# DiT block with adaLN, differential attention, gated MLP and product-key experts

A Trainium2 kernel in Tile, and a series of changes to it. Each change is traced through the code, then its result is given.

The kernel computes adaLN modulation rows into `mods`, normalises and modulates `x` and the context, projects them to keys, values, queries and gMLP inputs, and runs gMLP, differential attention and the output projection. A product-key top-16 search then selects experts, and the loop over 16 groups of 8 rows accumulates their output in `acc`. Most weights stream through `rawp`, are split into high and low F32R halves in `splp`, and each such product is three matmuls accumulated in PSUM; the adaLN weights are multiplied unsplit. Large activations rotate through seven 16 KiB slots of tag `big`, while scratch comes from `work_a` and, after `phase.close()`, from `work_b`. The scheduler derives the waits from each tile's accesses, and slots of a tag pass on when their earlier tile is released.

## The inputs

The reference program's inputs, by name, type and shape:

~~~text
x: float32 [1, 256, 2048]
c: float32 [1, 2048]
ctx: float32 [1, 256, 2048]
c_ctx: float32 [2048]
w_ada: float32 [1, 2048, 12288]
b_ada: float32 [1, 12288]
norm1_g: float32 [1, 2048]
norm2_g: float32 [1, 2048]
w_in: float32 [1, 2048, 5120]
gmlp_ln_g: float32 [1, 1024]
gmlp_ws: float32 [1, 8, 128, 128]
gmlp_bs: float32 [1, 8, 128]
q_norm_g: float32 [1, 64]
k_norm_g: float32 [1, 64]
lambda_q1: float32 [1, 64]
lambda_k1: float32 [1, 64]
lambda_q2: float32 [1, 64]
lambda_k2: float32 [1, 64]
subln_g: float32 [1, 128]
w_out: float32 [1, 2048, 2048]
peer_wq: float32 [1, 2048, 2048]
peer_keys: float32 [1, 8, 2, 128, 128]
peer_u: float32 [1, 16384, 2048]
peer_v: float32 [1, 16384, 2048]
~~~

## The kernel

This version passes the check below.

~~~python
from contextlib import ExitStack
import numpy as np
import concourse.bass as bass
import concourse.tile as tile
from concourse import mybir
from concourse.masks import make_identity
from concourse._compat import with_exitstack
F32 = mybir.dt.float32
F32R = mybir.dt.float32r
U32 = mybir.dt.uint32
AF = mybir.ActivationFunctionType
ALU = mybir.AluOpType
AX = mybir.AxisListType
PSUM = bass.MemoryType.PSUM
DRAM = bass.MemoryType.DRAM
P = 128
D = 2048
KT = D // P
T = 256
TT = T // P
H = 8
DQ = 64
EPS = 1e-6
LAM0 = 0.2
NE = 128
TOPK = 16
NEG = -3.0e38
NG = 8
LAG = 24
@with_exitstack
def dit_block(ctx: ExitStack, tc: tile.TileContext, xT, ctxT, cT, wada, bada, n1g, n2g, bg2,
              wkvq, wu, lng, wsT, gbs, qg, kg, lams, slg, rope, wout, wq, keysT, ut, vt, out):
    nc = tc.nc
    mm = nc.tensor.matmul
    V, S, G = nc.vector, nc.scalar, nc.gpsimd
    const = ctx.enter_context(tc.tile_pool(name="const", bufs=1))
    bigp = ctx.enter_context(tc.tile_pool(name="bigp", bufs=7))
    rawp = ctx.enter_context(tc.tile_pool(name="rawp", bufs=3))
    splp = ctx.enter_context(tc.tile_pool(name="splp", bufs=3))
    small = ctx.enter_context(tc.tile_pool(name="small", bufs=8))
    psz = ctx.enter_context(tc.tile_pool(name="psz", bufs=4, space=PSUM))
    psm = ctx.enter_context(tc.tile_pool(name="psm", bufs=2, space=PSUM))
    psn = ctx.enter_context(tc.tile_pool(name="psn", bufs=2, space=PSUM))
    dram = ctx.enter_context(tc.tile_pool(name="dram", bufs=8, space=DRAM))
    phase = ExitStack()
    work = phase.enter_context(tc.tile_pool(name="work_a", bufs=9))
    def big(shape, dt=F32):
        return bigp.tile(shape, dt, tag="big", name="big")
    def w2(shape, dt=F32):
        return work.tile(shape, dt, tag="w2", name="w2")
    def z512():
        return psz.tile([P, 512], F32, tag="z", name="z")
    def m512():
        return psm.tile([P, 512], F32, tag="m", name="m")
    def n512():
        return psn.tile([P, 512], F32, tag="n", name="n")
    def load(src):
        r = rawp.tile([P, 2048], F32, tag="raw", name="raw")
        nc.sync.dma_start(r, src)
        return r
    def split(raw, half):
        s = raw[:, half * 1024:(half + 1) * 1024]
        hi = splp.tile([P, 1024], F32R, tag="hi", name="hi")
        lo = splp.tile([P, 1024], F32R, tag="lo", name="lo")
        S.copy(hi, s)
        V.tensor_sub(lo, s, hi)
        return hi, lo
    def mm3(ps, ah, al, bh, bl, first, last):
        mm(ps, ah, bh, start=first, stop=False)
        mm(ps, ah, bl, start=False, stop=False)
        mm(ps, al, bh, start=False, stop=last)
    ct = const.tile([P, KT, 2], F32, name="ct")
    nc.scalar.dma_start(ct, cT)
    ctxs = big([P, KT, T])
    xs = big([P, KT, T])
    ident = const.tile([P, P], F32, name="ident")
    make_identity(nc, ident)
    ones_d = const.tile([P, P], F32, name="ones_d")
    G.memset(ones_d, 1.0 / D)
    ones_v = const.tile([P, P], F32, name="ones_v")
    G.memset(ones_v, 1.0 / P)
    iota = const.tile([P, P], F32, name="iota")
    G.iota(iota, pattern=[[1, P]], base=0, channel_multiplier=0, allow_small_or_imprecise_dtypes=True)
    eps = const.tile([P, 1], F32, name="eps")
    G.memset(eps, EPS)
    cs = const.tile([P, KT, 32], F32, name="cs")
    G.memset(cs, 0.0)
    S.activation(cs[:, :, 0:2], ct, AF.Silu)
    ba = const.tile([P, 6, KT], F32, name="ba")
    nc.scalar.dma_start(ba, bada)
    g1n = const.tile([P, KT], F32, name="g1n")
    nc.scalar.dma_start(g1n, n1g)
    g2n = const.tile([P, KT], F32, name="g2n")
    nc.scalar.dma_start(g2n, n2g)
    mods = const.tile([P, 7, KT], F32, name="mods")
    g2s = const.tile([P, 512], F32, name="g2s")
    def adaln(m, rows):
        acc = n512()
        for k in range(KT):
            r = load(wada[m, k])
            for j in range(4):
                mm(acc[32 * j:32 * j + 32, :], cs[:, k, :], r[:, j * 512:(j + 1) * 512],
                   start=(k == 0), stop=(k == KT - 1))
            yield
        if m == 5:
            V.tensor_copy(g2s, acc)
            return None
        sb = w2([P, 512])
        V.tensor_copy(sb, acc)
        tp = m512()
        for q in range(4):
            nc.tensor.transpose(tp[:, q * P:(q + 1) * P], sb[:, q * P:(q + 1) * P], ident)
        tv = tp.rearrange("p (q j r) -> p q j r", q=4, r=32)
        for i, row in enumerate(rows):
            V.tensor_tensor(mods[:, row, :].rearrange("p (j q) -> p q j", q=4), tv[:, :, :, i],
                            ba[:, m, :].rearrange("p (j q) -> p q j", q=4), op=ALU.add)
        return None
    def drain(gen):
        try:
            while True:
                next(gen)
        except StopIteration as e:
            return e.value
    def rms_rows(src, rb, ones):
        ps = n512()
        for k4 in range(KT // 4):
            sq = w2([P, 2, T]), w2([P, 2, T])
            for i in range(2):
                S.activation(sq[i], src[:, 4 * k4 + 2 * i:4 * k4 + 2 * i + 2, :], AF.Square)
            for kk in range(4):
                k = 4 * k4 + kk
                mm(ps[:, :T], ones, sq[kk // 2][:, kk % 2, :], start=(k == 0), stop=(k == KT - 1))
        finish_rms(rb, ps[:, :T])
    def finish_rms(rb, ps):
        sd = w2([P, T])
        S.activation(sd, ps, AF.Sqrt, bias=eps)
        V.reciprocal(rb, sd)
    def modulated(k, src, rb, gs, sh, hh, hl):
        t = work.tile([P, T], F32, tag="w1", name="w1", bufs=3)
        V.scalar_tensor_tensor(t, src[:, k, :], gs[:, k:k + 1], rb, op0=ALU.mult, op1=ALU.mult)
        S.activation(hh[:, k, :], t, AF.Identity, bias=sh[:, k:k + 1])
        V.scalar_tensor_tensor(hl[:, k, :], t, sh[:, k:k + 1], hh[:, k, :], op0=ALU.add, op1=ALU.subtract)
    drain(adaln(0, (0, 5)))
    nc.scalar.dma_start(xs, xT)
    nc.scalar.dma_start(ctxs, ctxT)
    gen1 = adaln(1, (1, 6))
    for _ in range(4):
        next(gen1)
    lg_sb = const.tile([P, 8], F32, name="lg_sb")
    nc.scalar.dma_start(lg_sb, lng)
    sl_sb = const.tile([P, 1], F32, name="sl_sb")
    nc.scalar.dma_start(sl_sb, slg)
    sl8 = const.tile([P, 1], F32, name="sl8")
    V.tensor_scalar(sl8, sl_sb, 1.0 - LAM0, None, op0=ALU.mult)
    gq_sb = const.tile([P, DQ], F32, name="gq_sb")
    nc.scalar.dma_start(gq_sb, qg.to_broadcast([P, DQ]))
    gk_sb = const.tile([P, DQ], F32, name="gk_sb")
    nc.scalar.dma_start(gk_sb, kg.to_broadcast([P, DQ]))
    lm_sb = const.tile([P, 4, DQ], F32, name="lm_sb")
    nc.scalar.dma_start(lm_sb, lams.to_broadcast([P, 4 * DQ]).rearrange("p (a d) -> p a d", d=DQ))
    rp = const.tile([P, TT, 2, 32], F32, name="rp")
    nc.scalar.dma_start(rp, rope)
    rtab = {}
    for nm, g in (("q", gq_sb), ("k", gk_sb)):
        for i in range(2):
            tb = const.tile([P, TT, 2, 32], F32, name=f"tb{nm}{i}")
            for t in range(TT):
                V.tensor_tensor(tb[:, t], g.rearrange("p (a d) -> p a d", a=2),
                                rp[:, t, i:i + 1, :].to_broadcast([P, 2, 32]), op=ALU.mult)
            rtab[nm, i] = tb
    lsum = const.tile([P, 2], F32, name="lsum")
    ljunk = const.tile([P, 2, DQ], F32, name="ljunk")
    V.tensor_tensor(ljunk, lm_sb.rearrange("p (a b) d -> p a b d", b=2)[:, :, 0, :],
                    lm_sb.rearrange("p (a b) d -> p a b d", b=2)[:, :, 1, :], op=ALU.mult)
    V.tensor_reduce(lsum, ljunk, axis=AX.X, op=ALU.add)
    rx = w2([P, T])
    rms_rows(xs, rx, ones_d)
    for _ in range(6):
        next(gen1)
    rc = w2([P, T])
    rms_rows(ctxs, rc, ones_d)
    drain(gen1)
    gs1 = const.tile([P, KT], F32, name="gs1")
    V.scalar_tensor_tensor(gs1, mods[:, 1, :], 1.0, g1n, op0=ALU.add, op1=ALU.mult)
    gsc = const.tile([P, KT], F32, name="gsc")
    V.scalar_tensor_tensor(gsc, mods[:, 6, :], 1.0, g1n, op0=ALU.add, op1=ALU.mult)
    hch, hcl = big([P, KT, T], F32R), big([P, KT, T], F32R)
    hxh, hxl = big([P, KT, T], F32R), big([P, KT, T], F32R)
    for k in range(KT):
        modulated(k, ctxs, rc, gsc, mods[:, 5, :], hch, hcl)
        modulated(k, xs, rx, gs1, mods[:, 0, :], hxh, hxl)
    ada = {2: adaln(2, (2,)), 3: adaln(3, (3,)), 4: adaln(4, (4,)), 5: adaln(5, (5,))}
    ada_order = [2, 3, 4, 5]
    def fill(n=1):
        while n and ada_order:
            try:
                next(ada[ada_order[0]])
                n -= 1
            except StopIteration:
                ada_order.pop(0)
    toks = {0: (hch, hcl, 0), 1: (hch, hcl, 1), 2: (hxh, hxl, 0), 3: (hxh, hxl, 1)}
    def tok_chunk(c, tl):
        ps = {t: z512() for t in tl}
        for kg4 in range(4):
            raw = load(wkvq[c, kg4])
            for half in range(2):
                hi, lo = split(raw, half)
                for kk in range(2):
                    k = 4 * kg4 + 2 * half + kk
                    wh, wl = hi[:, kk * 512:(kk + 1) * 512], lo[:, kk * 512:(kk + 1) * 512]
                    for t in tl:
                        hh, hl, tt = toks[t]
                        sl = slice(tt * P, (tt + 1) * P)
                        mm3(ps[t], hh[:, k, sl], hl[:, k, sl], wh, wl, k == 0, k == KT - 1)
            fill()
        return ps
    def qk_post(ps, t, nm, dst, hh0, pos):
        zs = w2([P, 8, DQ])
        S.copy(zs.rearrange("p a d -> p (a d)"), ps)
        sq = w2([P, 8, DQ])
        V.tensor_mul(sq, zs, zs)
        ms = small.tile([P, 8], F32, tag="s8", name="s8")
        V.tensor_reduce(ms, sq, axis=AX.X, op=ALU.add)
        sd = small.tile([P, 8], F32, tag="s8", name="s8")
        S.activation(sd, ms, AF.Sqrt, bias=eps, scale=1.0 / DQ)
        rs = small.tile([P, 8], F32, tag="s8", name="s8")
        V.reciprocal(rs, sd)
        zn = w2([P, 8, DQ])
        V.tensor_tensor(zn, zs, rs[:, :, None].to_broadcast([P, 8, DQ]), op=ALU.mult)
        kr = w2([P, 8, DQ])
        if t < 2:
            V.tensor_tensor(kr, zn, gk_sb[:, None, :].to_broadcast([P, 8, DQ]), op=ALU.mult)
        else:
            a = rtab[nm, 0][:, t - 2].rearrange("p a d -> p (a d)")[:, None, :].to_broadcast([P, 8, DQ])
            b = rtab[nm, 1][:, t - 2].rearrange("p a d -> p (a d)")[:, None, :].to_broadcast([P, 8, DQ])
            p1 = w2([P, 8, DQ])
            p2 = w2([P, 8, DQ])
            V.tensor_tensor(p1, zn, a, op=ALU.mult)
            G.tensor_tensor(p2, zn, b, op=ALU.mult)
            V.tensor_tensor(kr[:, :, 0:32], p1[:, :, 0:32], p2[:, :, 32:64], op=ALU.subtract)
            V.tensor_tensor(kr[:, :, 32:64], p1[:, :, 32:64], p2[:, :, 0:32], op=ALU.add)
        tp = m512()
        krf = kr.rearrange("p a d -> p (a d)")
        for i in range(4):
            nc.tensor.transpose(tp[:, i * P:(i + 1) * P], krf[:, i * P:(i + 1) * P], ident)
        S.copy(dst[:, hh0:hh0 + 4, pos * P:(pos + 1) * P], tp.rearrange("p (h t) -> p h t", h=4))
    kTt = big([P, H, 512])
    for c in range(2):
        ps = tok_chunk(c, (0, 1, 2, 3))
        for t in range(4):
            qk_post(ps[t], t, "k", kTt, 4 * c, t)
    vtok = big([P, 4, 1024])
    for c in range(2):
        ps = tok_chunk(2 + c, (0, 1, 2, 3))
        for t in range(4):
            (V.tensor_copy if t % 2 else S.copy)(vtok[:, t, c * 512:(c + 1) * 512], ps[t])
    qv = big([P, 4096])
    qTt = qv[:, 0:2048].rearrange("p (h t) -> p h t", h=H)
    va = qv[:, 2048:4096].rearrange("p (t n) -> p t n", t=TT)
    for c in range(2):
        ps = tok_chunk(4 + c, (2, 3))
        for t in range(2, 4):
            qk_post(ps[t], t, "q", qTt, 4 * c, t - 2)
    for c in range(2):
        ps = tok_chunk(6 + c, (2, 3))
        for t in range(2, 4):
            S.activation(va[:, t - 2, c * 512:(c + 1) * 512], ps[t], AF.Gelu)
    ugb = big([P, 4096])
    ugt = ugb[:, 0:2048].rearrange("p (g t) -> p g t", g=8)
    ws_sb = ugb[:, 2048:3072].rearrange("p (g q) -> p g q", q=P)
    nc.scalar.dma_start(ws_sb, wsT)
    bs_sb = ugb[:, 3072:4096].rearrange("p (g q) -> p g q", q=P)
    nc.scalar.dma_start(bs_sb, gbs.to_broadcast([P, 8 * P]).rearrange("p (g q) -> p g q", q=P))
    def feat_chunk(src, ah, al, evac):
        raw = load(src)
        ps = z512()
        for half in range(2):
            hi, lo = split(raw, half)
            for kk in range(8):
                k = 8 * half + kk
                wh, wl = hi[:, kk * P:(kk + 1) * P], lo[:, kk * P:(kk + 1) * P]
                mm3(ps[:, :T], wh, wl, ah[:, k, :], al[:, k, :], k == 0, k == KT - 1)
        evac(ps[:, :T])
    for j in range(8):
        feat_chunk(wu[j], hxh, hxl, lambda ps: S.activation(ugt[:, j, :], ps, AF.Gelu))
        if j % 2:
            fill()
    mixh, mixl = big([P, KT, T], F32R), big([P, KT, T], F32R)
    for t in range(TT):
        vv = va[:, t].rearrange("p (g c) -> p g c", c=P)
        mu = small.tile([P, 8], F32, tag="s8", name="s8")
        V.tensor_reduce(mu, vv, axis=AX.X, op=ALU.add)
        m2 = small.tile([P, 8], F32, tag="s8", name="s8")
        V.tensor_scalar(m2, mu, 1.0 / P, None, op0=ALU.mult)
        V.tensor_tensor(vv, vv, m2[:, :, None].to_broadcast([P, 8, P]), op=ALU.subtract)
        ms = small.tile([P, 8], F32, tag="s8", name="s8")
        for i in range(2):
            sq = w2([P, 4, P])
            S.activation(sq, vv[:, 4 * i:4 * i + 4, :], AF.Square)
            V.tensor_reduce(ms[:, 4 * i:4 * i + 4], sq, axis=AX.X, op=ALU.add)
        sd = small.tile([P, 8], F32, tag="s8", name="s8")
        S.activation(sd, ms, AF.Sqrt, bias=eps, scale=1.0 / P)
        rs = small.tile([P, 8], F32, tag="s8", name="s8")
        V.reciprocal(rs, sd)
        V.tensor_tensor(vv, vv, rs[:, :, None].to_broadcast([P, 8, P]), op=ALU.mult)
        for g4 in range(2):
            ps = m512()
            for gi in range(4):
                g = 4 * g4 + gi
                mm(ps[:, gi * P:(gi + 1) * P], vv[:, g, :], ws_sb[:, g, :], start=True, stop=True)
            a1 = w2([P, 4, P])
            for gi in range(4):
                g = 4 * g4 + gi
                V.scalar_tensor_tensor(a1[:, gi, :], ps[:, gi * P:(gi + 1) * P], lg_sb[:, g:g + 1],
                                       bs_sb[:, g, :], op0=ALU.mult, op1=ALU.add)
            a2 = w2([P, 4, P])
            sl = slice(t * P, (t + 1) * P)
            V.tensor_tensor(a2, a1, ugt[:, 4 * g4:4 * g4 + 4, sl], op=ALU.mult)
            S.copy(mixh[:, 4 * g4:4 * g4 + 4, sl], a2)
            V.tensor_tensor(mixl[:, 4 * g4:4 * g4 + 4, sl], a2, mixh[:, 4 * g4:4 * g4 + 4, sl],
                            op=ALU.subtract)
    lexp = const.tile([P, 2], F32, name="lexp")
    S.activation(lexp, lsum, AF.Exp)
    nlam = const.tile([P, 1], F32, name="nlam")
    V.tensor_sub(nlam, lexp[:, 1:2], lexp[:, 0:1])
    V.tensor_scalar(nlam, nlam, -LAM0, None, op0=ALU.add)
    attn_o = {}
    def attend(h):
        aT = [w2([P, 2, T]) for _ in range(2)]
        for t in range(TT):
            pr, zz = [], []
            for c in range(2):
                sp = z512()
                mm(sp, qTt[c * DQ:(c + 1) * DQ, h, t * P:(t + 1) * P], kTt[c * DQ:(c + 1) * DQ, h, :],
                   start=True, stop=True)
                mx = small.tile([P, 1], F32, tag="s1", name="s1")
                V.tensor_reduce(mx, sp, axis=AX.X, op=ALU.max)
                nm = small.tile([P, 1], F32, tag="s1", name="s1")
                V.tensor_scalar(nm, mx, -DQ ** -0.5, None, op0=ALU.mult)
                p = w2([P, 512])
                zt = small.tile([P, 1], F32, tag="s1", name="s1")
                S.activation(p, sp, AF.Exp, bias=nm, scale=DQ ** -0.5, accum_out=zt)
                rz = small.tile([P, 1], F32, tag="s1", name="s1")
                V.reciprocal(rz, zt)
                pr.append(p)
                zz.append(rz)
            V.tensor_scalar(pr[1], pr[1], zz[1], nlam, op0=ALU.mult, op1=ALU.mult)
            V.scalar_tensor_tensor(pr[0], pr[0], zz[0], pr[1], op0=ALU.mult, op1=ALU.add)
            tp = m512()
            for kc in range(4):
                nc.tensor.transpose(tp[:, kc * P:(kc + 1) * P], pr[0][:, kc * P:(kc + 1) * P], ident)
            for i in range(2):
                S.copy(aT[i][:, :, t * P:(t + 1) * P],
                       tp.rearrange("p (k q) -> p k q", k=4)[:, 2 * i:2 * i + 2, :])
        op = z512()
        for kc in range(4):
            mm(op[:, :T], vtok[:, kc, h * P:(h + 1) * P], aT[kc // 2][:, kc % 2, :], start=(kc == 0),
               stop=(kc == 3))
        V.tensor_copy(attn_o[h], op[:, :T])
    osb = big([P, H, T])
    for h in range(H):
        attn_o[h] = osb[:, h, :]
        attend(h)
        fill(2)
    for h in range(H):
        sq = work.tile([P, T], F32, tag="w1", name="w1", bufs=3)
        S.activation(sq, osb[:, h, :], AF.Square)
        ps = m512()
        mm(ps[:, :T], ones_v, sq, start=True, stop=True)
        sd = work.tile([P, T], F32, tag="w1", name="w1", bufs=3)
        S.activation(sd, ps[:, :T], AF.Sqrt, bias=eps)
        rs = work.tile([P, T], F32, tag="w1", name="w1", bufs=3)
        V.reciprocal(rs, sd)
        V.scalar_tensor_tensor(osb[:, h, :], osb[:, h, :], sl8, rs, op0=ALU.mult, op1=ALU.mult)
        S.copy(mixh[:, 8 + h, :], osb[:, h, :])
        V.tensor_sub(mixl[:, 8 + h, :], osb[:, h, :], mixh[:, 8 + h, :])
        fill(1)
    while ada_order and ada_order[0] < 5:
        fill(1)
    rms2 = n512()
    pend = []
    def flush_sq(last):
        k, sq = pend.pop(0)
        mm(rms2[:, :T], ones_d, sq, start=(k == 0), stop=last)
    for j in range(KT):
        def evac(ps):
            V.scalar_tensor_tensor(xs[:, j, :], ps, mods[:, 2, j:j + 1], xs[:, j, :], op0=ALU.mult, op1=ALU.add)
            sq = work.tile([P, T], F32, tag="w1", name="w1", bufs=3)
            S.activation(sq, xs[:, j, :], AF.Square)
            pend.append((j, sq))
        feat_chunk(wout[j], mixh, mixl, evac)
        if len(pend) > 1:
            flush_sq(False)
    flush_sq(True)
    r2 = w2([P, T])
    finish_rms(r2, rms2[:, :T])
    while ada_order:
        fill(1)
    gs2 = const.tile([P, KT], F32, name="gs2")
    V.scalar_tensor_tensor(gs2, mods[:, 4, :], 1.0, g2n, op0=ALU.add, op1=ALU.mult)
    h2h, h2l = big([P, KT, T], F32R), big([P, KT, T], F32R)
    for k in range(KT):
        modulated(k, xs, r2, gs2, mods[:, 3, :], h2h, h2l)
    xtok = big([P, TT, D])
    for t in range(TT):
        for k4 in range(4):
            tp = m512()
            for kk in range(4):
                nc.tensor.transpose(tp[:, kk * P:(kk + 1) * P], xs[:, 4 * k4 + kk, t * P:(t + 1) * P], ident)
            S.copy(xtok[:, t, k4 * 512:(k4 + 1) * 512], tp)
    phase.close()
    work = phase.enter_context(tc.tile_pool(name="work_b", bufs=2))
    kt_tk = big([P, 4096])
    tk2 = big([P, 2048])
    keys = kt_tk[:, 0:2048].rearrange("p (j n) -> p j n", n=NE)
    nc.scalar.dma_start(keys, keysT)
    tkv = kt_tk[:, 2048:2560].rearrange("p (t j s) -> p t j s", t=TT, j=16)
    tki = tk2[:, 0:512].bitcast(U32).rearrange("p (t j s) -> p t j s", t=TT, j=16)
    tkf = kt_tk[:, 2560:3072].rearrange("p (t j s) -> p t j s", t=TT, j=16)
    tops = kt_tk[:, 3072:3328].rearrange("p (t h s) -> p t h s", t=TT, h=H)
    tpos = tk2[:, 512:768].bitcast(U32).rearrange("p (t h s) -> p t h s", t=TT, h=H)
    expi = kt_tk[:, 3328:4096].rearrange("p (c t s) -> p c t s", c=3, t=TT)
    def top16(vals, vout, iout, scratch):
        V.max(vout[:, 0:8], vals)
        V.max_index(iout[:, 0:8], vout[:, 0:8], vals)
        V.match_replace(scratch, vout[:, 0:8], vals, NEG)
        V.max(vout[:, 8:16], scratch)
        V.max_index(iout[:, 8:16], vout[:, 8:16], scratch)
    for j in range(16):
        def evac(ps):
            qp = work.tile([P, T], F32, tag="w1", name="w1", bufs=3)
            S.copy(qp, ps)
            sp = m512()
            for t in range(TT):
                mm(sp[:, t * P:(t + 1) * P], qp[:, t * P:(t + 1) * P], keys[:, j, :], start=True, stop=True)
            ss = work.tile([P, T], F32, tag="w1", name="w1", bufs=3)
            S.copy(ss, sp[:, :T])
            for t in range(TT):
                sc = small.tile([P, P], F32, tag="sc", name="sc", bufs=2)
                top16(ss[:, t * P:(t + 1) * P], tkv[:, t, j, :], tki[:, t, j, :], sc)
        feat_chunk(wq[j], h2h, h2l, evac)
    for t in range(TT):
        V.tensor_copy(tkf[:, t], tki[:, t])
        for h in range(H):
            cd = work.tile([P, 16, 16], F32, tag="w1", name="w1", bufs=3)
            V.tensor_tensor(cd, tkv[:, t, 2 * h, :, None].to_broadcast([P, 16, 16]),
                            tkv[:, t, 2 * h + 1, None, :].to_broadcast([P, 16, 16]), op=ALU.add)
            c2 = work.tile([P, T], F32, tag="w1", name="w1", bufs=3)
            top16(cd.rearrange("p a b -> p (a b)"), tops[:, t, h, :], tpos[:, t, h, :], c2)
        df = small.tile([P, H, TOPK], F32, tag="g", name="g", bufs=3)
        V.tensor_tensor(df, tops[:, t], tops[:, t, :, 0:1].to_broadcast([P, H, TOPK]), op=ALU.subtract)
        S.activation(df, df, AF.Exp)
        zs = small.tile([P, 8], F32, tag="s8", name="s8")
        V.tensor_reduce(zs, df, axis=AX.X, op=ALU.add)
        rz = small.tile([P, 8], F32, tag="s8", name="s8")
        V.reciprocal(rz, zs)
        V.tensor_tensor(expi[:, 2, t].rearrange("p (h s) -> p h s", h=H), df,
                        rz[:, :, None].to_broadcast([P, H, TOPK]), op=ALU.mult)
        for c in range(2):
            pu = small.tile([P, H, TOPK], U32, tag="gu", name="gu", bufs=2)
            if c == 0:
                V.tensor_scalar(pu, tpos[:, t], 4, None, op0=ALU.logical_shift_right)
            else:
                V.tensor_scalar(pu, tpos[:, t], 15, None, op0=ALU.bitwise_and)
            pf = small.tile([P, H, TOPK], F32, tag="g", name="g", bufs=3)
            V.tensor_copy(pf, pu)
            for h in range(H):
                oh = work.tile([P, TOPK, 16], F32, tag="w1", name="w1", bufs=3)
                V.tensor_tensor(oh, pf[:, h, :, None].to_broadcast([P, TOPK, 16]),
                                iota[:, None, 0:16].to_broadcast([P, TOPK, 16]), op=ALU.is_equal)
                V.tensor_tensor(oh, oh, tkf[:, t, 2 * h + c, None, :].to_broadcast([P, TOPK, 16]), op=ALU.mult)
                V.tensor_reduce(expi[:, c, t, h * TOPK:(h + 1) * TOPK], oh, axis=AX.X, op=ALU.add)
    eT = tk2[:, 768:1536].rearrange("p (c t) -> p c t", c=3)
    for c in range(3):
        tp = m512()
        for t in range(TT):
            nc.tensor.transpose(tp[:, t * P:(t + 1) * P], expi[:, c, t, :], ident)
        S.copy(eT[:, c, :], tp[:, :T])
    TB = 32
    wd = []
    for tc8 in range(T // TB):
        st = big([P, NE, TB])
        for t4 in range(TB // 4):
            ps = n512()
            for i in range(4):
                t = tc8 * TB + t4 * 4 + i
                pa = small.tile([P, P], F32, tag="pa", name="pa", bufs=2)
                ob = small.tile([P, P], F32, tag="ob", name="ob", bufs=2)
                V.tensor_scalar(pa, iota, eT[:, 0, t:t + 1], eT[:, 2, t:t + 1], op0=ALU.is_equal, op1=ALU.mult)
                V.tensor_scalar(ob, iota, eT[:, 1, t:t + 1], None, op0=ALU.is_equal)
                mm(ps[:, i * P:(i + 1) * P], ob, pa, start=True, stop=True)
            S.copy(st[:, :, t4 * 4:t4 * 4 + 4], ps.rearrange("p (t a) -> p a t", t=4))
        wdt = dram.tile([P, NE, TB], F32, tag="wd", name="wd")
        nc.scalar.dma_start(wdt, st)
        wd.append(wdt)
    acc = big([P, TT, D])
    gel = {}
    def u_tile(a):
        raw = load(ut[a])
        ps = m512()
        for half in range(2):
            hi, lo = split(raw, half)
            for kk in range(8):
                k = 8 * half + kk
                mm3(ps[:, :T], hi[:, kk * P:(kk + 1) * P], lo[:, kk * P:(kk + 1) * P], h2h[:, k, :], h2l[:, k, :],
                    k == 0, k == KT - 1)
        g = work.tile([P, T], F32, tag="ge", name="ge", bufs=NG)
        S.activation(g, ps[:, :T], AF.Gelu)
        gel[a] = g
    def w_group(gr):
        gt = big([P, 2, NG, T], F32R)
        wt = work.tile([P, T // TB, NG, TB], F32, tag="wt", name="wt", bufs=1)
        for c in range(T // TB):
            nc.scalar.dma_start(wt[:, c], wd[c][:, gr * NG:(gr + 1) * NG, :])
        for i in range(NG):
            a = gr * NG + i
            g = gel.pop(a)
            V.tensor_tensor(g.rearrange("p (c t) -> p c t", t=TB), g.rearrange("p (c t) -> p c t", t=TB),
                            wt[:, :, i, :], op=ALU.mult)
            S.copy(gt[:, 0, i, :], g)
            V.tensor_sub(gt[:, 1, i, :], g, gt[:, 0, i, :])
        return gt
    def v_quarter(gr, q, gt):
        ps = [z512(), z512()]
        for pc in range(NG // 4):
            raw = load(vt[gr, q, pc])
            for half in range(2):
                hi, lo = split(raw, half)
                for ii in range(2):
                    i = pc * 4 + half * 2 + ii
                    vh, vl = hi[:, ii * 512:(ii + 1) * 512], lo[:, ii * 512:(ii + 1) * 512]
                    for t in range(TT):
                        sl = slice(t * P, (t + 1) * P)
                        mm3(ps[t], gt[:, 0, i, sl], gt[:, 1, i, sl], vh, vl, i == 0, i == NG - 1)
        for t in range(TT):
            dst = acc[:, t, q * 512:(q + 1) * 512]
            if gr == 0:
                S.copy(dst, ps[t])
            else:
                V.tensor_tensor(dst, dst, ps[t], op=ALU.add)
    NGR = NE // NG
    for a in range(NG):
        u_tile(a)
    for gr in range(NGR):
        gt = w_group(gr)
        for q in range(4):
            if gr + 1 < NGR:
                for i in range(NG // 4):
                    u_tile((gr + 1) * NG + q * (NG // 4) + i)
            v_quarter(gr, q, gt)
    for q in range(4):
        sel = small.tile([P, P], F32, tag="pa", name="pa", bufs=2)
        G.memset(sel, 0.0)
        G.memset(sel[32 * q:32 * q + 1, :], 1.0)
        ps = n512()
        mm(ps, sel, g2s, start=True, stop=True)
        bq = w2([P, 512])
        nc.scalar.dma_start(bq, bg2[:, q * 512:(q + 1) * 512].to_broadcast([P, 512]))
        gq = w2([P, 512])
        V.tensor_tensor(gq, ps, bq, op=ALU.add)
        for t in range(TT):
            sl = slice(q * 512, (q + 1) * 512)
            o = w2([P, 512])
            V.tensor_tensor(o, acc[:, t, sl], gq, op=ALU.mult)
            V.tensor_tensor(o, o, xtok[:, t, sl], op=ALU.add)
            nc.sync.dma_start(out[t * P:(t + 1) * P, sl], o)
    phase.close()
def _c(a):
    return np.ascontiguousarray(a)
def _layout(i):
    f = {}
    def kmaj(a):
        return _c(a.reshape(KT, P, -1).transpose(1, 0, 2))
    f["xT"] = kmaj(i["x"][0].T)
    f["ctxT"] = kmaj(i["ctx"][0].T)
    f["cT"] = kmaj(np.stack([i["c"][0], i["c_ctx"]], axis=1))
    f["wada"] = _c(i["w_ada"][0].reshape(KT, P, 6, D).transpose(2, 0, 1, 3))
    f["bada"] = _c(i["b_ada"][0].reshape(6, KT, P).transpose(2, 0, 1))
    f["n1g"] = _c(i["norm1_g"][0].reshape(KT, P).T)
    f["n2g"] = _c(i["norm2_g"][0].reshape(KT, P).T)
    f["bg2"] = _c(i["b_ada"][0][5 * D:].reshape(1, D))
    w = i["w_in"][0]
    perm = np.concatenate([np.arange(0, DQ, 2), np.arange(1, DQ, 2)])
    pc = (np.arange(16)[:, None] * DQ + perm[None, :]).reshape(-1)
    wu, wva, wqq, wk, wv = (w[:, j * 1024:(j + 1) * 1024] for j in range(5))
    cat = np.concatenate([wk[:, pc], wv, wqq[:, pc], wva], axis=1)
    f["wkvq"] = _c(cat.reshape(4, 4, P, 8, 512).transpose(3, 0, 2, 1, 4)).reshape(8, 4, P, 2048)
    def colt(a):
        n = a.shape[1] // P
        return _c(a.reshape(KT, P, n, P).transpose(2, 1, 0, 3)).reshape(n, P, 2048)
    f["wu"] = colt(wu)
    f["lng"] = _c(i["gmlp_ln_g"][0].reshape(8, P).T)
    f["wsT"] = _c(i["gmlp_ws"][0].transpose(2, 0, 1))
    f["gbs"] = _c(i["gmlp_bs"][0].reshape(1, 8 * P))
    f["qg"] = _c(i["q_norm_g"][0][perm].reshape(1, DQ))
    f["kg"] = _c(i["k_norm_g"][0][perm].reshape(1, DQ))
    f["lams"] = _c(np.concatenate([i["lambda_q1"][0], i["lambda_k1"][0], i["lambda_q2"][0],
                                   i["lambda_k2"][0]]).reshape(1, 4 * DQ))
    f["slg"] = _c(i["subln_g"][0].reshape(P, 1))
    pos = np.arange(T)
    inv = (np.float32(10000.0) ** (-np.arange(16, dtype=np.float32) / np.float32(16))).astype(np.float32)
    ang = np.concatenate([(pos // 64).astype(np.float32)[:, None] * inv,
                          (pos % 64).astype(np.float32)[:, None] * inv], axis=1)
    cs = np.stack([np.cos(ang), np.sin(ang)], axis=1).astype(np.float32)
    f["rope"] = _c(cs.reshape(TT, P, 2, 32).transpose(1, 0, 2, 3))
    f["wout"] = colt(i["w_out"][0])
    f["wq"] = colt(i["peer_wq"][0])
    f["keysT"] = _c(i["peer_keys"][0].transpose(3, 0, 1, 2).reshape(P, 16, NE))
    f["ut"] = _c(i["peer_u"][0].reshape(NE, NE, KT, P).transpose(0, 3, 2, 1)).reshape(NE, P, 2048)
    f["vt"] = _c(i["peer_v"][0].reshape(NE // NG, NG // 4, 4, NE, 4, 512).transpose(0, 4, 1, 3, 2, 5)
                 ).reshape(NE // NG, 4, NG // 4, P, 2048)
    return f
_ORDER = ["xT", "ctxT", "cT", "wada", "bada", "n1g", "n2g", "bg2", "wkvq", "wu", "lng", "wsT", "gbs", "qg", "kg",
          "lams", "slg", "rope", "wout", "wq", "keysT", "ut", "vt"]
def kernel(**inputs):
    import concourse.bacc as _bacc
    from concourse.bass_utils import run_bass_kernel_spmd as _run
    f = _layout({k: np.asarray(v) for k, v in inputs.items()})
    nc = _bacc.Bacc("TRN2", target_bir_lowering=False, num_devices=1)
    args = {n: nc.dram_tensor(f"in_{n}", f[n].shape, mybir.dt.from_np(f[n].dtype), kind="ExternalInput").ap()
            for n in _ORDER}
    o = nc.dram_tensor("out_0", (T, D), F32, kind="ExternalOutput").ap()
    with tile.TileContext(nc) as tc:
        dit_block(tc, *[args[n] for n in _ORDER], o)
    r = _run(nc, [{f"in_{n}": f[n] for n in _ORDER}], core_ids=[0])
    return np.asarray(r.results[0]["out_0"]).reshape(1, T, D)
~~~

## The check

Each version is built for the chip and then run in the instruction-level simulator with its race detector on. The run must end, and the outputs must be finite and agree with the reference within bounds. A version can fail by a data race (a PSUM bank conflict among them), a semaphore race, a deadlock, NaN or inf, wrong values, a read of memory that it has not written, or a refusal by the build. The simulator fills memory that was never written with NaN and refuses most reads of bytes that still belong to an earlier tile. Tile gives a tile its slot at its first write; tiles of one tag take their slots in the order in which the code first writes them, while other ready work may be reordered; a deadlock over slots is found when the kernel is built.

## Change 1, to the kernel above

~~~diff
--- before.py
+++ after.py
@@ -27,6 +27,7 @@
 NEG = -3.0e38
 NG = 8
 LAG = 24
+_tap = None
 @with_exitstack
 def dit_block(ctx: ExitStack, tc: tile.TileContext, xT, ctxT, cT, wada, bada, n1g, n2g, bg2,
               wkvq, wu, lng, wsT, gbs, qg, kg, lams, slg, rope, wout, wq, keysT, ut, vt, out):
@@ -92,8 +93,7 @@
     nc.scalar.dma_start(g1n, n1g)
     g2n = const.tile([P, KT], F32, name="g2n")
     nc.scalar.dma_start(g2n, n2g)
-    mods = const.tile([P, 7, KT], F32, name="mods")
-    g2s = const.tile([P, 512], F32, name="g2s")
+    mods = const.tile([P, 8, KT], F32, name="mods")
     def adaln(m, rows):
         acc = n512()
         for k in range(KT):
@@ -102,11 +102,10 @@
                 mm(acc[32 * j:32 * j + 32, :], cs[:, k, :], r[:, j * 512:(j + 1) * 512],
                    start=(k == 0), stop=(k == KT - 1))
             yield
-        if m == 5:
-            V.tensor_copy(g2s, acc)
-            return None
         sb = w2([P, 512])
         V.tensor_copy(sb, acc)
+        if m == 5:
+            return sb
         tp = m512()
         for q in range(4):
             nc.tensor.transpose(tp[:, q * P:(q + 1) * P], sb[:, q * P:(q + 1) * P], ident)
@@ -140,10 +139,10 @@
         V.scalar_tensor_tensor(t, src[:, k, :], gs[:, k:k + 1], rb, op0=ALU.mult, op1=ALU.mult)
         S.activation(hh[:, k, :], t, AF.Identity, bias=sh[:, k:k + 1])
         V.scalar_tensor_tensor(hl[:, k, :], t, sh[:, k:k + 1], hh[:, k, :], op0=ALU.add, op1=ALU.subtract)
-    drain(adaln(0, (0, 5)))
+    drain(adaln(0, (0, 6)))
     nc.scalar.dma_start(xs, xT)
     nc.scalar.dma_start(ctxs, ctxT)
-    gen1 = adaln(1, (1, 6))
+    gen1 = adaln(1, (1, 7))
     for _ in range(4):
         next(gen1)
     lg_sb = const.tile([P, 8], F32, name="lg_sb")
@@ -183,21 +182,22 @@
     gs1 = const.tile([P, KT], F32, name="gs1")
     V.scalar_tensor_tensor(gs1, mods[:, 1, :], 1.0, g1n, op0=ALU.add, op1=ALU.mult)
     gsc = const.tile([P, KT], F32, name="gsc")
-    V.scalar_tensor_tensor(gsc, mods[:, 6, :], 1.0, g1n, op0=ALU.add, op1=ALU.mult)
+    V.scalar_tensor_tensor(gsc, mods[:, 7, :], 1.0, g1n, op0=ALU.add, op1=ALU.mult)
     hch, hcl = big([P, KT, T], F32R), big([P, KT, T], F32R)
     hxh, hxl = big([P, KT, T], F32R), big([P, KT, T], F32R)
     for k in range(KT):
-        modulated(k, ctxs, rc, gsc, mods[:, 5, :], hch, hcl)
+        modulated(k, ctxs, rc, gsc, mods[:, 6, :], hch, hcl)
         modulated(k, xs, rx, gs1, mods[:, 0, :], hxh, hxl)
     ada = {2: adaln(2, (2,)), 3: adaln(3, (3,)), 4: adaln(4, (4,)), 5: adaln(5, (5,))}
+    ada_out = {}
     ada_order = [2, 3, 4, 5]
     def fill(n=1):
         while n and ada_order:
             try:
                 next(ada[ada_order[0]])
                 n -= 1
-            except StopIteration:
-                ada_order.pop(0)
+            except StopIteration as e:
+                ada_out[ada_order.pop(0)] = e.value
     toks = {0: (hch, hcl, 0), 1: (hch, hcl, 1), 2: (hxh, hxl, 0), 3: (hxh, hxl, 1)}
     def tok_chunk(c, tl):
         ps = {t: z512() for t in tl}
@@ -285,6 +285,8 @@
         feat_chunk(wu[j], hxh, hxl, lambda ps: S.activation(ugt[:, j, :], ps, AF.Gelu))
         if j % 2:
             fill()
+    if _tap:
+        _tap("mods", mods); _tap("kT", kTt); _tap("qT", qTt); _tap("vtok", vtok); _tap("va", va); _tap("ug", ugt)
     mixh, mixl = big([P, KT, T], F32R), big([P, KT, T], F32R)
     for t in range(TT):
         vv = va[:, t].rearrange("p (g c) -> p g c", c=P)
@@ -375,6 +377,8 @@
         S.copy(mixh[:, 8 + h, :], osb[:, h, :])
         V.tensor_sub(mixl[:, 8 + h, :], osb[:, h, :], mixh[:, 8 + h, :])
         fill(1)
+    if _tap:
+        _tap("osb", osb)
     while ada_order and ada_order[0] < 5:
         fill(1)
     rms2 = n512()
@@ -401,6 +405,8 @@
     h2h, h2l = big([P, KT, T], F32R), big([P, KT, T], F32R)
     for k in range(KT):
         modulated(k, xs, r2, gs2, mods[:, 3, :], h2h, h2l)
+    if _tap:
+        _tap("xnew", xs)
     xtok = big([P, TT, D])
     for t in range(TT):
         for k4 in range(4):
@@ -439,6 +445,8 @@
                 sc = small.tile([P, P], F32, tag="sc", name="sc", bufs=2)
                 top16(ss[:, t * P:(t + 1) * P], tkv[:, t, j, :], tki[:, t, j, :], sc)
         feat_chunk(wq[j], h2h, h2l, evac)
+    if _tap:
+        _tap("tkv", tkv)
     for t in range(TT):
         V.tensor_copy(tkf[:, t], tki[:, t])
         for h in range(H):
@@ -476,6 +484,8 @@
         for t in range(TT):
             nc.tensor.transpose(tp[:, t * P:(t + 1) * P], expi[:, c, t, :], ident)
         S.copy(eT[:, c, :], tp[:, :T])
+    if _tap:
+        _tap("eT", eT)
     TB = 32
     wd = []
     for tc8 in range(T // TB):
@@ -548,6 +558,10 @@
                 for i in range(NG // 4):
                     u_tile((gr + 1) * NG + q * (NG // 4) + i)
             v_quarter(gr, q, gt)
+    if _tap:
+        _tap("acc", acc)
+    sel = const.tile([P, P], F32, name="sel")
+    g2s = ada_out[5]
     for q in range(4):
         sel = small.tile([P, P], F32, tag="pa", name="pa", bufs=2)
         G.memset(sel, 0.0)
~~~

The change widens `mods` to eight rows, moves the context rows to 6 and 7, adds inert `_tap` hooks, and replaces the `const` tile `g2s` with the `w2` tile that `adaln` returns through `ada_out[5]`. Two things are to be checked: whether `sb` still owns its bytes when `mm(ps, sel, g2s)` reads it after `phase.close()`, and whether every `mods` row read is one that `adaln` wrote.

For `m == 5`, `adaln` copies `acc` into `sb = w2([P, 512])`, one of nine `w2` slots of `work_a`, and `ada_out[5]` carries it to `mm(ps, sel, g2s, start=True, stop=True)` in the closing loop. In between, `phase.close()` ends `work_a` (21 KiB) and `work_b` (23 KiB) opens over the same bytes. The `w1` tiles of `work_b`, written first by `S.copy(qp, ps)`, must wait until `sb` is released.

That release needs the closing `mm`. Its `sel` has tag `pa`, so it is first written after the 256 `pa` tiles of the `st` loop. Those read `eT`, which comes from the `top16` results of the `wq` loop, which need `qp`: the circle closes. Meanwhile four `wq` chunks keep all 4 `z` slots, the next chunk's matmuls have no `z`, waiting splits hold all 3 `hi` slots, and loads behind them fill all 3 `raw` slots.

In `mods`, rows 0 to 4, 6 and 7 are written and exactly those are read, so that place is sound. The kernel deadlocks over `sb`.

Verdict: it deadlocks.

Result: the version deadlocked.

~~~text
DeadlockException: Deadlock detected!
Tile z_5450 (needed by I-5455, InstMatmult from kernel.py::70) is waiting for a slot of tag 'z' (without tag= or offset=, a tile's tag is its name) of pool 'psz' (bufs=4); all of that tag's slots are held by z_5138, z_5216, z_5294, z_5372.
Tile hi_5557 (needed by I-5559, InstTensorCopy from kernel.py::66) is waiting for a slot of tag 'hi' (without tag= or offset=, a tile's tag is its name) of pool 'splp' (bufs=3); all of that tag's slots are held by hi_5451, hi_5479, hi_5529.
Tile raw_5760 (needed by I-5761, InstDMACopy from kernel.py::60) is waiting for a slot of tag 'raw' (without tag= or offset=, a tile's tag is its name) of pool 'rawp' (bufs=3); all of that tag's slots are held by raw_5526, raw_5604, raw_5682.
[cut]
~~~

## Change 2, to the kernel above

This one passes the check and is taken as given; a later change starts from it.

~~~diff
--- before.py
+++ after.py
@@ -27,6 +27,7 @@
 NEG = -3.0e38
 NG = 8
 LAG = 24
+_tap = None
 @with_exitstack
 def dit_block(ctx: ExitStack, tc: tile.TileContext, xT, ctxT, cT, wada, bada, n1g, n2g, bg2,
               wkvq, wu, lng, wsT, gbs, qg, kg, lams, slg, rope, wout, wq, keysT, ut, vt, out):
@@ -285,6 +286,8 @@
         feat_chunk(wu[j], hxh, hxl, lambda ps: S.activation(ugt[:, j, :], ps, AF.Gelu))
         if j % 2:
             fill()
+    if _tap:
+        _tap("kT", kTt); _tap("qT", qTt); _tap("vtok", vtok); _tap("va", va); _tap("ug", ugt)
     mixh, mixl = big([P, KT, T], F32R), big([P, KT, T], F32R)
     for t in range(TT):
         vv = va[:, t].rearrange("p (g c) -> p g c", c=P)
@@ -375,6 +378,8 @@
         S.copy(mixh[:, 8 + h, :], osb[:, h, :])
         V.tensor_sub(mixl[:, 8 + h, :], osb[:, h, :], mixh[:, 8 + h, :])
         fill(1)
+    if _tap:
+        _tap("osb", osb)
     while ada_order and ada_order[0] < 5:
         fill(1)
     rms2 = n512()
@@ -401,6 +406,8 @@
     h2h, h2l = big([P, KT, T], F32R), big([P, KT, T], F32R)
     for k in range(KT):
         modulated(k, xs, r2, gs2, mods[:, 3, :], h2h, h2l)
+    if _tap:
+        _tap("xnew", xs); _tap("mods", mods)
     xtok = big([P, TT, D])
     for t in range(TT):
         for k4 in range(4):
@@ -439,6 +446,8 @@
                 sc = small.tile([P, P], F32, tag="sc", name="sc", bufs=2)
                 top16(ss[:, t * P:(t + 1) * P], tkv[:, t, j, :], tki[:, t, j, :], sc)
         feat_chunk(wq[j], h2h, h2l, evac)
+    if _tap:
+        _tap("tkv", tkv)
     for t in range(TT):
         V.tensor_copy(tkf[:, t], tki[:, t])
         for h in range(H):
@@ -476,6 +485,8 @@
         for t in range(TT):
             nc.tensor.transpose(tp[:, t * P:(t + 1) * P], expi[:, c, t, :], ident)
         S.copy(eT[:, c, :], tp[:, :T])
+    if _tap:
+        _tap("eT", eT)
     TB = 32
     wd = []
     for tc8 in range(T // TB):
@@ -548,6 +559,8 @@
                 for i in range(NG // 4):
                     u_tile((gr + 1) * NG + q * (NG // 4) + i)
             v_quarter(gr, q, gt)
+    if _tap:
+        _tap("acc", acc)
     for q in range(4):
         sel = small.tile([P, P], F32, tag="pa", name="pa", bufs=2)
         G.memset(sel, 0.0)
~~~

## Change 3, on top of change 2

This one passes the check and is taken as given; later changes start from it.

~~~diff
--- before.py
+++ after.py
@@ -93,7 +93,7 @@
     nc.scalar.dma_start(g1n, n1g)
     g2n = const.tile([P, KT], F32, name="g2n")
     nc.scalar.dma_start(g2n, n2g)
-    mods = const.tile([P, 7, KT], F32, name="mods")
+    mods = const.tile([P, 8, KT], F32, name="mods")
     g2s = const.tile([P, 512], F32, name="g2s")
     def adaln(m, rows):
         acc = n512()
@@ -141,10 +141,10 @@
         V.scalar_tensor_tensor(t, src[:, k, :], gs[:, k:k + 1], rb, op0=ALU.mult, op1=ALU.mult)
         S.activation(hh[:, k, :], t, AF.Identity, bias=sh[:, k:k + 1])
         V.scalar_tensor_tensor(hl[:, k, :], t, sh[:, k:k + 1], hh[:, k, :], op0=ALU.add, op1=ALU.subtract)
-    drain(adaln(0, (0, 5)))
+    drain(adaln(0, (0, 6)))
     nc.scalar.dma_start(xs, xT)
     nc.scalar.dma_start(ctxs, ctxT)
-    gen1 = adaln(1, (1, 6))
+    gen1 = adaln(1, (1, 7))
     for _ in range(4):
         next(gen1)
     lg_sb = const.tile([P, 8], F32, name="lg_sb")
@@ -184,13 +184,14 @@
     gs1 = const.tile([P, KT], F32, name="gs1")
     V.scalar_tensor_tensor(gs1, mods[:, 1, :], 1.0, g1n, op0=ALU.add, op1=ALU.mult)
     gsc = const.tile([P, KT], F32, name="gsc")
-    V.scalar_tensor_tensor(gsc, mods[:, 6, :], 1.0, g1n, op0=ALU.add, op1=ALU.mult)
+    V.scalar_tensor_tensor(gsc, mods[:, 7, :], 1.0, g1n, op0=ALU.add, op1=ALU.mult)
     hch, hcl = big([P, KT, T], F32R), big([P, KT, T], F32R)
     hxh, hxl = big([P, KT, T], F32R), big([P, KT, T], F32R)
     for k in range(KT):
-        modulated(k, ctxs, rc, gsc, mods[:, 5, :], hch, hcl)
+        modulated(k, ctxs, rc, gsc, mods[:, 6, :], hch, hcl)
         modulated(k, xs, rx, gs1, mods[:, 0, :], hxh, hxl)
     ada = {2: adaln(2, (2,)), 3: adaln(3, (3,)), 4: adaln(4, (4,)), 5: adaln(5, (5,))}
+    ada_out = {}
     ada_order = [2, 3, 4, 5]
     def fill(n=1):
         while n and ada_order:
@@ -287,7 +288,7 @@
         if j % 2:
             fill()
     if _tap:
-        _tap("kT", kTt); _tap("qT", qTt); _tap("vtok", vtok); _tap("va", va); _tap("ug", ugt)
+        _tap("mods", mods); _tap("kT", kTt); _tap("qT", qTt); _tap("vtok", vtok); _tap("va", va); _tap("ug", ugt)
     mixh, mixl = big([P, KT, T], F32R), big([P, KT, T], F32R)
     for t in range(TT):
         vv = va[:, t].rearrange("p (g c) -> p g c", c=P)
@@ -407,7 +408,7 @@
     for k in range(KT):
         modulated(k, xs, r2, gs2, mods[:, 3, :], h2h, h2l)
     if _tap:
-        _tap("xnew", xs); _tap("mods", mods)
+        _tap("xnew", xs)
     xtok = big([P, TT, D])
     for t in range(TT):
         for k4 in range(4):
~~~

## Change 4, on top of change 3

~~~diff
--- before.py
+++ after.py
@@ -191,7 +191,6 @@
         modulated(k, ctxs, rc, gsc, mods[:, 6, :], hch, hcl)
         modulated(k, xs, rx, gs1, mods[:, 0, :], hxh, hxl)
     ada = {2: adaln(2, (2,)), 3: adaln(3, (3,)), 4: adaln(4, (4,)), 5: adaln(5, (5,))}
-    ada_out = {}
     ada_order = [2, 3, 4, 5]
     def fill(n=1):
         while n and ada_order:
@@ -423,10 +422,10 @@
     keys = kt_tk[:, 0:2048].rearrange("p (j n) -> p j n", n=NE)
     nc.scalar.dma_start(keys, keysT)
     tkv = kt_tk[:, 2048:2560].rearrange("p (t j s) -> p t j s", t=TT, j=16)
-    tki = tk2[:, 0:512].bitcast(U32).rearrange("p (t j s) -> p t j s", t=TT, j=16)
+    tki = const.tile([P, TT, 16, TOPK], U32, name="tki")
     tkf = kt_tk[:, 2560:3072].rearrange("p (t j s) -> p t j s", t=TT, j=16)
     tops = kt_tk[:, 3072:3328].rearrange("p (t h s) -> p t h s", t=TT, h=H)
-    tpos = tk2[:, 512:768].bitcast(U32).rearrange("p (t h s) -> p t h s", t=TT, h=H)
+    tpos = const.tile([P, TT, H, TOPK], U32, name="tpos")
     expi = kt_tk[:, 3328:4096].rearrange("p (c t s) -> p c t s", c=3, t=TT)
     def top16(vals, vout, iout, scratch):
         V.max(vout[:, 0:8], vals)
@@ -480,7 +479,7 @@
                                 iota[:, None, 0:16].to_broadcast([P, TOPK, 16]), op=ALU.is_equal)
                 V.tensor_tensor(oh, oh, tkf[:, t, 2 * h + c, None, :].to_broadcast([P, TOPK, 16]), op=ALU.mult)
                 V.tensor_reduce(expi[:, c, t, h * TOPK:(h + 1) * TOPK], oh, axis=AX.X, op=ALU.add)
-    eT = tk2[:, 768:1536].rearrange("p (c t) -> p c t", c=3)
+    eT = const.tile([P, 3, T], F32, name="eT")
     for c in range(3):
         tp = m512()
         for t in range(TT):
~~~

The change gives `tki`, `tpos` and `eT` their own `const` tiles in place of views into `tk2`, whose allocation stays, and deletes `ada_out`. Two things are to be checked: whether the larger `const` pool fits in SBUF beside `bigp`, `rawp`, `splp`, `small` and `work_b`, and whether `tk2`, left without a writer, has no reader and does not disturb the slots of tag `big`.

Per partition, `bigp` takes 7 × 16 = 112 KiB, `rawp` 24, `splp` 24 and `small` 6, together 166 KiB. The earlier `const` tiles add about 12 KiB, and the new ones add 2 for `tki`, 1 for `tpos` and 3 for `eT`. The Trainium skill's page "SBUF — State Buffer" gives about 208 KiB usable on trn2, so just under 24 KiB is left. `work_b` needs 3 for `w1`, 8 for `ge`, 8 for `wt` and 4 for `w2`, which is 23 KiB; `work_a`, closed before it opens, needed 21. Both fit.

After the change no line slices `tk2`: its three views are now separate tiles. A tile takes a slot at its first write, so `tk2` takes none of the seven `big` slots, and `st` has one more to rotate through.

The new tiles keep the old element counts of 512, 256 and 768. `top16` writes all 16 entries of every `tki` and `tpos` slice before they are read, and the three `S.copy(eT[:, c, :], tp[:, :T])` fill `eT`. `ada_out` had no reader.

Verdict: it passes the check.

Result: the version passed the check.

## Change 5, on top of change 3

~~~diff
--- before.py
+++ after.py
@@ -147,6 +147,10 @@
     gen1 = adaln(1, (1, 7))
     for _ in range(4):
         next(gen1)
+    ws_sb = const.tile([P, 8, P], F32, name="ws_sb")
+    nc.scalar.dma_start(ws_sb, wsT)
+    bs_sb = const.tile([P, 8, P], F32, name="bs_sb")
+    nc.scalar.dma_start(bs_sb, gbs.to_broadcast([P, 8 * P]).rearrange("p (g q) -> p g q", q=P))
     lg_sb = const.tile([P, 8], F32, name="lg_sb")
     nc.scalar.dma_start(lg_sb, lng)
     sl_sb = const.tile([P, 1], F32, name="sl_sb")
@@ -198,8 +202,8 @@
             try:
                 next(ada[ada_order[0]])
                 n -= 1
-            except StopIteration:
-                ada_order.pop(0)
+            except StopIteration as e:
+                ada_out[ada_order.pop(0)] = e.value
     toks = {0: (hch, hcl, 0), 1: (hch, hcl, 1), 2: (hxh, hxl, 0), 3: (hxh, hxl, 1)}
     def tok_chunk(c, tl):
         ps = {t: z512() for t in tl}
~~~

The change allocates `ws_sb` and `bs_sb` early as `const` tiles and loads them there, while the later views into `ugb` remain, and makes `fill` store generator values in `ada_out`. Two things are to be checked: whether the `const` pool with both new tiles still fits in SBUF beside the other pools, and whether the gMLP loop reads `ws_sb` and `bs_sb` from a binding that has been loaded.

The two new `const` tiles are `[P, 8, P]` in F32, 4 KiB per partition each. The earlier `const` tiles come to about 12 KiB, so the pool grows to about 20. Beside it stand `bigp` with 7 × 16 = 112 KiB, `rawp` with 24, `splp` with 24 and `small` with 6, for about 186 KiB in all. The Trainium skill's page "SBUF — State Buffer" gives about 208 KiB usable on trn2, which leaves under 22 KiB. `work_a` needs 9 × 2 + 3 × 1 = 21 KiB and still fits. After `phase.close()`, `work_b` needs 3 for `w1`, 8 for `ge`, 8 for `wt` and 4 for `w2`, so 23 KiB. It finds no room, and the build stops at that pool.

For the gMLP loop, the names `ws_sb` and `bs_sb` are bound again to views of `ugb`, which are loaded by their own DMAs. The loop would read loaded data, and the new tiles have a writer but no reader. `ada_out` exists in the version it starts from, and each generator stores None there. The missing space alone decides.

Verdict: the build refuses it.

Result: the version was refused by the build.

~~~text
ValueError: Not enough space for pool "work_b" with 23 kb per partition, max_allocated=0 in MemoryType.SB. There was 21.8125 kb per partition left
  Pool allocated at kernel.py:424
  line 642, in kernel: dit_block(tc, *[args[n] for n in _ORDER], o)
~~~
